# A change to a kernel

A Trainium2 kernel in raw Bass. Each change is traced through the code before it is run; then its result is given, and at the end why.

## The inputs

From the reference program:

~~~python
D_MODEL = 1024
BATCH = 1
SEQ = 512
DEPTH = 1
GRID_W = 64
CTX_LEN = 256
DN_HEADS = 4
DN_DK = 128
DN_DV = 128
DN_QK = DN_HEADS * DN_DK
DN_WIDTH = DN_HEADS * DN_DV
DN_CONV_DIM = 2 * DN_QK + DN_WIDTH
SHORT_CONV = 7
CHUNK = 64
CF_CH = 512
CF_K = 31
D_MIX = DN_WIDTH + CF_CH
OFF_Z = DN_CONV_DIM
OFF_BA = OFF_Z + DN_WIDTH
OFF_CF = OFF_BA + 4 * DN_HEADS
D_IN = OFF_CF + 2 * CF_CH
N_EXPERTS = 64
TOP_K = 6
N_GROUPS = 8
TOPK_GROUPS = 4
D_EXPERT = 256
D_SHARED = 256
ROUTED_SCALE = 2.5
MOE_BLOCK = 128
EPS = 1e-6
DEPTH_2 = 2
N_MIXERS = 2
N_RWKV = (DEPTH_2 + N_MIXERS - 1) // N_MIXERS
N_MLA = DEPTH_2 // N_MIXERS
NORM_EPS = 1e-6
RWKV_HEAD = 64
RWKV_HEADS = D_MODEL // RWKV_HEAD
DECAY_LORA = 64
ICLR_LORA = 64
GN_EPS = 64e-5
N_DIR = 2
MLA_HEADS = 16
QK_NOPE = 64
QK_ROPE = 32
V_HEAD = 64
Q_LORA = 384
KV_LORA = 256
MLA_GATE = MLA_HEADS * V_HEAD
MLA_IN = Q_LORA + KV_LORA + QK_ROPE + MLA_GATE
ROPE_THETA = 10000.0
Q_BLOCK = 128
_drawn_inputs = setup_inputs
def setup_inputs(seed=0):
    out = dict(first_inputs(seed))
    for name, value in second_inputs(seed + 1).items():
        if name != "x":
            out[name + "_2"] = value
    return out
def setup_inputs(seed=0):
    import zlib
    import numpy as np
    out = dict(_drawn_inputs(seed))
    spreads = {}
    factors = {'ctx': 3.147,
     'c_ctx': 4.871,
     'g_mix': 3.051,
     'dn_norm_g': 3.258,
     'cf_ln_g': 3.809,
     'cf_ln_b': 4.56,
     'g_final': 2.72,
     'norm_g_2': 3.564,
     'rwkv_w1_2': 8.0,
     'rwkv_w2_2': 8.0,
     'rwkv_a0_2': 8.0,
     'rwkv_k_k_2': 3.235,
     'rwkv_k_a_2': 3.672,
     'rwkv_lnx_g_2': 7.849,
     'rwkv_lnx_b_2': 8.0,
     'mla_q_norm_g_2': 8.0,
     'mla_w_qb_2': 3.534,
     'mla_kv_norm_g_2': 8.0}
    for name, (base, spread) in spreads.items():
        noise = np.random.default_rng([zlib.crc32(name.encode()), seed]).standard_normal(out[name].shape)
        drawn = base * np.exp(spread * noise) if base else spread * noise
        out[name] = jnp.asarray(drawn.astype(out[name].dtype))
    for name, factor in factors.items():
        out[name] = (out[name] * factor).astype(out[name].dtype)
    return out
~~~

## The kernel

This version passes the check below. Parts that the changes do not touch are left out, as marked.

~~~python
from contextlib import ExitStack, contextmanager
import concourse.bass as bass
from concourse import mybir
F32 = mybir.dt.float32
ALU = mybir.AluOpType
ACT = mybir.ActivationFunctionType
AX = mybir.AxisListType
P = 128
D = 1024
KD = D // P
TC, TX = 256, 512
NT = (TC + TX) // P
JC = TC // P
# ... lines 14 to 28 left out
H2 = 16
HD = 64
# ... lines 31 to 35 left out
def held(nc, stack, names):
    return {n: stack.enter_context(nc.semaphore("held_" + n)) for n in names.split()}
@contextmanager
def phase(nc, names, before=None, later=None):
# ... lines 40 to 54 left out
class Chain:
    def __init__(self, eng, sem):
        self.eng, self.sem, self.n = eng, sem, 0
    def __call__(self, ins):
        self.put(ins)
        self.wait()
    def put(self, ins):
        self.n += 1
        ins.then_inc(self.sem, 1)
    def wait(self, back=0):
        if self.n - back > 0:
            self.eng.wait_ge(self.sem, self.n - back)
# ... lines 67 to 72 left out
SLOT_COL = MIX_COL + 4 + P
# ... lines 74 to 76 left out
RC = 32
# ... lines 78 to 110 left out
        at = PAIR_COL + d * (LANE_COL - PAIR_COL) // 2
# ... lines 112 to 134 left out
    half = 16
# ... lines 136 to 139 left out
    for at in (0, 64):
# ... lines 141 to 145 left out
    at, where = 0, {}
# ... lines 147 to 158 left out
WCH = 512
RING = 3
class Stream:
    NAMES = " mw0 mw1 mw2 m_bias m_part m_evac m_added m_sum m_row "
    def __init__(self, K, S, buf, items, banks, ring=None):
        self.K, self.S, self.items, self.N = K, S, items, len(items)
        self.ring = buf("mod_ring", [P, min(RING, self.N), KD, WCH]) if ring is None else ring
        self.sums = buf("mod_sums", [P, 2, WCH])
        self.row = buf("mod_row", [2, self.N * WCH])
        self.parts, self.total = banks
        self.w_in = (S["mw0"], S["mw1"], S["mw2"])
# ... lines 170 to 173 left out
    def load(self, sp, c):
        if c >= RING:
            sp.wait_ge(self.S["m_part"], c - RING + 1)
        _, w, _, n = self.items[c]
        sp.dma_start(self.ring[:, c % RING, :, :], w.rearrange("(p k) n -> p k n", k=KD)[:, :, n * WCH:(n + 1) * WCH])\
            .then_inc(self.w_in[c % RING], 16)
# ... lines 180 to 201 left out
    def sum(self, pe, c):
        pe.wait_ge(self.S["m_added"], c + 1)
        if c:
            pe.wait_ge(self.S["m_row"], c)
        pe.matmul(self.K.bank[self.total][0:2, :], self.K.const[:, SUM_COL:SUM_COL + 2], self.sums[:, c % 2, :],
                  start=True, stop=True).then_inc(self.S["m_sum"], 1)
# ... lines 208 to 218 left out
    src = [bank[:, n * KD * 2:(n + 1) * KD * 2].rearrange("p (k r) -> p k r", r=2) for n in range(2)]
# ... lines 220 to 225 left out
        src = I[name] if name in ("c_ctx", "c_ctx_2") else I[name][0]
# ... lines 227 to 248 left out
        buf = lambda name, shape: c.enter_context(sbuf(nc, name, shape, F32))
# ... lines 250 to 252 left out
        M = Stream(K, S, buf, [(vecs[0], I["w_mod"][0], I["b_mod"][0], n) for n in range(4)], (4, 5))
# ... lines 254 to 333 left out
def norm_turn(K, tiles, gain, shift, known, ahead=None, room=()):
    nc = K.nc
    N, ctx = len(tiles), [n for n, j in enumerate(tiles) if j < JC]
# ... lines 337 to 343 left out
        turned = lambda k, r: (k // 2 + 1) * 2 if r else k + 1 + (KD if ctx else 0)
# ... lines 345 to 397 left out
MIXER_SEMS = " ".join(f"w_in{i}" for i in range(RING))
# ... lines 399 to 409 left out
        w_in = (S["w_in0"], S["w_in1"], S["w_in2"])
# ... lines 411 to 508 left out
    N, W = 2 * H1, NT * H1
# ... lines 510 to 512 left out
        buf = lambda name, shape: c.enter_context(sbuf(nc, name, shape, F32))
        M = Stream(K, S, buf, [(vecs[0], I["w_mod"][0], I["b_mod"][0], n) for n in (10, 11)], (4, 5))
# ... lines 515 to 570 left out
            def square(f):
                if f >= 1:
                    act.wait_ge(S["sq_done"], f)
                act.activation(sq[:, f, :], C[:, f, :], ACT.Square).then_inc(S["sq_done"], 1)
# ... lines 575 to 656 left out
        buf = lambda name, shape: c.enter_context(sbuf(nc, name, shape, F32))
        M = Stream(K, S, buf, [(vecs[0], I["w_mod"][0], I["b_mod"][0], n) for n in range(4, 10)], (4, 5))
# ... lines 659 to 693 left out
                dve.tensor_tensor(z[:, m, :], z[:, m, :], inv[:, :], ALU.mult).then_inc(S["normed"], 1)
# ... lines 695 to 758 left out
def delta_blocks(K, C, G, O, St, LT, IT, QE, lane_in, lane_out):
    nc = K.nc
    B = P // RC
# ... lines 762 to 765 left out
        buf = lambda name, shape: c.enter_context(sbuf(nc, "db_" + name, shape, F32))
# ... lines 767 to 771 left out
        wide = lambda q, d, j: G[q][:, d, j, :].unsqueeze(2).broadcast_to([P, H1, P])
# ... lines 773 to 927 left out
            dve.tensor_copy(lin[:, 1], w[1].rearrange("p s t -> p t s")).then_inc(S["turned"], 1)
def delta_states(K, Ktok, Vtok, G, O, St, LT, IT, QE, lane_out):
    nc = K.nc
    B, N = P // RC, NT
# ... lines 932 to 935 left out
        buf = lambda name, shape: c.enter_context(sbuf(nc, "ds_" + name, shape, F32))
        Z = buf("inverse", [P, 2, 2, H1, P])
        X, Y, nW, Vn, Kb, Bv, Kd = (buf(n, [P, 2, H1, P]) for n in ("turned", "y", "w", "v", "kb", "bv", "kd"))
        four = lambda b: b[:, :].rearrange("p (h t) -> p h t", h=H1)
        wide = lambda q, d, j: G[q][:, d, j, :].unsqueeze(2).broadcast_to([P, H1, P])
        at = lambda bank, h: bank[:, h * P:(h + 1) * P]
# ... lines 942 to 1014 left out
            def weights(i, d):
                pe.wait_ge(S["z_out"], nth(i, d))
                pe.wait_ge(S["kb_out"], nth(i, d))
                four_of(K.bank[A_[d]], Kb[:, d], Z[:, i % 2, d], S["w_mm"])
            def values(i, d):
                pe.wait_ge(S["bv_out"], nth(i, d))
                pe.wait_ge(S["w_out"], nth(i, d))
                if i:
                    pe.wait_ge(S["s_out"], nth(i - 1, d))
                    if with_output(i - 1):
                        pe.wait_ge(S["o_out"], nth(i - 1 - JC, d))
                for h in range(H1):
                    pe.matmul(at(K.bank[V_BANK[d]], h), Z[:, i % 2, d, h, :], Bv[:, d, h, :], start=True, stop=False)
                    mm = pe.matmul(at(K.bank[V_BANK[d]], h), nW[:, d, h, :], St[d][:, h, :], start=False, stop=True)
                mm.then_inc(S["v_mm"], 1)
            def state(i, d):
                pe.wait_ge(S["kd_out"], nth(i, d))
                pe.wait_ge(S["v_out"], nth(i, d))
                four_of(K.bank[S_BANK[d]], Kd[:, d], Vn[:, d], S["s_mm"])
# ... lines 1034 to 1148 left out
def output_projection(K, srcT, w, gates, tiles, first_col, L, wb, delta=None, final=None):
# ... lines 1150 to 1152 left out
        w_in = (S["wo_in0"], S["wo_in1"])
        units = [(n, j) for n in range(2) for j in tiles]
        N = len(tiles)
        xs = c.enter_context(sbuf(nc, "wo_stats", [P, 3, NT], F32))
        def square(act, i, j, junk):
            act.wait_ge(S["added"], N + i + 1)
            if i:
                act.wait_ge(S["x_sq"], i)
            act.activation(junk, K.X[:, j, :], ACT.Square, accum_out=xs[:, 0, i:i + 1]).then_inc(S["x_sq"], 1)
# ... lines 1162 to 1233 left out
            def norm(i):
                dve.wait_ge(S["x_rms"], i + 1)
                dve.reciprocal(xs[:, 2, i:i + 1], xs[:, 1, i:i + 1]).then_inc(S["x_step"], 1)
                dve.wait_ge(S["x_step"], i + 1)
                dve.wait_ge(S["g_in"], 16)
                x = K.X[:, tiles[i], :]
                dve.scalar_tensor_tensor(out=x, in0=x, scalar=xs[:, 2, i:i + 1], in1=gb[:, :],
                                         op0=ALU.mult, op1=ALU.mult).then_inc(S["normed"], 1)
# ... lines 1242 to 1249 left out
                dve.tensor_tensor(x, x, t[:, u % 2, :], ALU.add).then_inc(S["added"], 1)
# ... lines 1251 to 1271 left out
    step(dve.scalar_tensor_tensor(out=eq, in0=run, scalar=k + 0.5, in1=eq, op0=ALU.is_le, op1=ALU.mult))
    step(dve.tensor_tensor(keep, keep, eq, ALU.add))
class NextMods:
    SEMS = "vec_in vec_zero mod_silu sh_in" + Stream.NAMES
    def __init__(self, K, I, Wb, H):
        flat = Wb[:, 1:AT_ONCE, :, :].rearrange("p s w n -> p (s w n)")
        ring = flat[:, 0:RING * KD * WCH].rearrange("p (r k n) -> p r k n", r=RING, k=KD)
        at, self.H = RING * KD * WCH, H
        sums = flat[:, at:at + 2 * WCH].rearrange("p (a n) -> p a n", a=2)
        row = flat[0:2, at + 2 * WCH:at + 8 * WCH]
        self.silu = flat[:, at + 8 * WCH:at + 9 * WCH].rearrange("p (k n) -> p k n", k=KD)
        self.vec = flat[:, at + 9 * WCH:at + 9 * WCH + 4 * KD].rearrange("p (n k) -> p n k", n=4)
        place = {"mod_sums": sums, "mod_row": row}
        self.M = Stream(K, H, lambda name, shape: place[name],
                        [(self.silu, I["mod_w_2"][0], I["mod_b_2"][0], n) for n in range(6)], (4, 5), ring)
# ... lines 1287 to 1295 left out
    nc, M = K.nc, mods.M
    with ExitStack() as c, phase(nc, "mm_done sig_done v_step", R, mods.H) as (block, S):
        buf = lambda name, shape: c.enter_context(sbuf(nc, "rt_" + name, shape, F32))
# ... lines 1299 to 1372 left out
def load_expert(eng, Wb, s, srcs, sem, which=(0, 1, 2)):
    for w in which:
        eng.dma_start(Wb[:, s, w, :], srcs[w].rearrange("(p k) n -> p (k n)", p=P)).then_inc(sem, 16)
TOP_K = 6
# ... lines 1377 to 1397 left out
    M = mods.M
    with ExitStack() as c, phase(nc, names, mods.H, G) as (block, S):
        buf = lambda name, shape, dt=F32: c.enter_context(sbuf(nc, "dp_" + name, shape, dt))
# ... lines 1401 to 1406 left out
        which, ext = buf("which", [P, FURTHER // 3, NE]), buf("ext", [P, 1 + FURTHER + AHEAD])
# ... lines 1408 to 1413 left out
        rows = Hg[:, 0:2, :]
        sg, aT = buf("silu", [P, TX]), buf("act", [P, 2, TX])
        first = K.const[:, SLOT_COL:SLOT_COL + NE]
# ... lines 1417 to 1651 left out
        for W, at, n in groups:
# ... lines 1653 to 1661 left out
        for W, at, n in groups:
# ... lines 1663 to 1665 left out
RING_H, RING_X, RING_Y = 3, 2, 3
# ... lines 1667 to 1698 left out
    N = PASSES
# ... lines 1700 to 1703 left out
        got, st = ([S[f"got{n}"] for n in range(RING_H)], [S[f"st{n}"] for n in range(RING_Y)])
        Wb, Hg, XT, act_, aT, sg, yb = B
# ... lines 1706 to 1857 left out
        Wb, Hg, XT, act_, aT, sg, yb = B
        gu, dn, got, st = ([S[n + "0"], S[n + "1"]] for n in ("gu", "dn", "got", "st"))
        T_, U_, A_, Y_ = (0, 1), (2, 3), 4, (5, 6)
        at = [[2 * p + n for n in range(2)] for p in range(2)]
# ... lines 1862 to 1961 left out
def combine(K, I, acc, ys, w_of, spare, inv):
    nc = K.nc
    gate = K.gate[:, 1, :]
    LOADS = [(j, h) for j in range(JX) for h in range(2)]
    names = ("added gated ctx_in g_in sq_done rms_done v_step normed rms2_done " + " ".join(f"in{n}" for n in range(len(LOADS))))
    with ExitStack() as c, phase(nc, names) as (block, S):
        buf = lambda name, shape: c.enter_context(sbuf(nc, name, shape, F32))
        gb, junk, st = buf("gain", [P, D]), buf("junk", [P, D]), buf("stats", [P, 5, NT])
        rows = spare[:, 0:JX * TOP_K * D].rearrange("p (j k n) -> p j k n", j=JX, k=TOP_K)
# ... lines 1971 to 1983 left out
            def square(x, out, behind):
                if behind:
                    act.wait_ge(S["sq_done"], behind)
                squares[0] += 1
                act.activation(junk[:, :], x, ACT.Square, accum_out=out).then_inc(S["sq_done"], 1)
# ... lines 1989 to 2008 left out
        def _(dve):
            def norm(j):
                dve.wait_ge(S["rms_done"], j + 1)
                dve.reciprocal(st[:, 2, j:j + 1], st[:, 1, j:j + 1]).then_inc(S["v_step"], 1)
                dve.wait_ge(S["v_step"], j + 1)
                dve.wait_ge(S["g_in"], 16)
                x = K.X[:, JC + j, :]
                dve.scalar_tensor_tensor(out=x, in0=x, scalar=st[:, 2, j:j + 1], in1=gb[:, :],
                                         op0=ALU.mult, op1=ALU.mult).then_inc(S["normed"], 1)
# ... lines 2018 to 2026 left out
                dve.tensor_tensor(acc[:, j, :], acc[:, j, :], gate, ALU.mult).then_inc(S["gated"], 1)
                dve.wait_ge(S["gated"], 2 * j + 1)
                dve.tensor_tensor(K.X[:, JC + j, :], K.X[:, JC + j, :], acc[:, j, :], ALU.add).then_inc(S["gated"], 1)
# ... lines 2030 to 2034 left out
def mixture(K, I, scratch):
# ... lines 2036 to 2038 left out
    src = lambda e: tuple(a[0][bass.ds(e, 1)].rearrange("o k n -> (o k) n")
                          for a in (I["exp_w_gate"], I["exp_w_up"], I["exp_w_down"]))
    shared = (I["sh_w_gate"][0], I["sh_w_up"][0], I["sh_w_down"][0])
    with ExitStack() as c:
        sb = lambda name, shape, dt=F32, s=c: s.enter_context(sbuf(nc, name, shape, dt))
# ... lines 2044 to 2050 left out
        G = held(nc, c, GATHERED)
        spare = K.hT[:, :, :].rearrange("p k t -> p (k t)")
        acc = spare[:, 0:JX * D].rearrange("p (j n) -> p j n", j=JX)
        with ExitStack() as c2:
            rw, bias = sb("rt_w", [P, KD, NE], F32, c2), sb("rt_bias", [P, NE], F32, c2)
            R = held(nc, c2, "in_done")
# ... lines 2057 to 2065 left out
        with ExitStack() as c2:
            yb = sb("slot_out", [P, RING_Y, D], F32, c2)
            XT = spare[:, JX * D:].rearrange("p (s k t) -> p s k t", s=RING_X, k=KD)
# ... lines 2069 to 2071 left out
            B = (Wb, Hg, XT, act_, aT, sg, yb)
# ... lines 2073 to 2081 left out
V_, GATE_, N_RW = 0, 1, 2
# ... lines 2083 to 2101 left out
def rwkv_heads(K, I, rw, fm, lane_in, lane_out, Dg, bonus, tokens, H, E, wr, w2):
    nc = K.nc
    CH, CT, NC = P // RC, KD, TT // RC
# ... lines 2105 to 2109 left out
    with ExitStack() as c, phase(nc, names, H) as (block, S):
        buf = lambda name, shape: c.enter_context(sbuf(nc, "rh_" + name, shape, F32))
# ... lines 2112 to 2117 left out
        sums, C = buf("sums", [P, TT]), buf("upto", [P, NC, RC + 1])
        rows, par, sel = buf("rows", [7 * KD, P]), buf("cols", [P, 7, KD]), buf("sel", [P, KD, 2])
        flat = lambda t: t[:, :, :].rearrange("p a n -> p (a n)")
        R = flat(K.gate)[:, 0:TT]
# ... lines 2122 to 2133 left out
        before = (slice(0, RC), slice(1, RC + 1))
        st, lane_st = (S["st0"], S["st1"], S["st2"], S["st3"]), (S["lane_st0"], S["lane_st1"])
# ... lines 2136 to 2435 left out
        def _(dve):
# ... lines 2437 to 2467 left out
                dve.tensor_copy(sel[r, :, q:q + 1], par[r, RK_P, :].unsqueeze(2)).then_inc(S["sel_set"], 1)
# ... lines 2469 to 2565 left out
            for i in range(0, NT, 2):
# ... lines 2567 to 2569 left out
                for k in range(1, RC - 1):
                    n = RC - 1 - k
                    part = [a[:, 0:k * n].rearrange("p (s t) -> p s t", t=n) for a in pr]
                    for w, a in zip(wk, part):
                        lane.wait(1)
                        lane.put(dve.tensor_tensor(a, w[:, 0:k, k:k + 1].broadcast_to([P, k, n]),
                                                   w[:, k:k + 1, k + 1:RC].broadcast_to([P, k, n]), ALU.mult))
                    for w, a in zip(wk, part):
                        lane.wait(1)
                        lane.put(dve.tensor_tensor(w[:, 0:k, k + 1:RC], w[:, 0:k, k + 1:RC], a, ALU.add))
                lane.wait()
                for w in wk:
                    dve.memset(w.rearrange("p s t -> p (s t)")[:, 0::RC + 1], 1.0).then_inc(S["diag_set"], 1)
# ... lines 2583 to 2608 stand in the diff
        E_, O_ = slice(0, HD), slice(HD, P)
        ident_at, k_at, b_at = (slice(0, HD), slice(HD, P)), (slice(HD, W), slice(RC, HD)), (slice(W, P), slice(0, RC))
        ki_at, kb_at = (slice(0, W), slice(RC, P)), (slice(HD, P), slice(0, HD))
        vside = (slice(HD, HD + RC), slice(RC, HD))
        sside = (slice(HD + RC, P), slice(0, RC))
# ... lines 2614 to 2616 left out
        def _(sp):
            def load(u, half):
# ... lines 2619 to 2637 left out
            def values(u):
                j = units[u][2]
                if u < 2:
                    sp.wait_ge(S[f"clr{u}"], 1)
                else:
                    sp.wait_ge(S["y_mm"], CH // 2 * (u - 1))
                for ch in range(CH):
                    v = rw[V_, j * P + ch * RC:j * P + (ch + 1) * RC, :].rearrange("t (h n) -> t h n", n=HD)
                    for p in range(2):
                        sp.dma_start(RV[vside[p], u % 2, ch, p::2, :], v[:, p::2, :]).then_inc(v_in[u % 2], 16)
# ... lines 2648 to 2660 left out
            for u in range(N):
                load(u, 1)
                values(u)
                if u >= 2:
                    store(u - 2, CH - 1)
                if u + 1 < N:
# ... lines 2667 to 2677 stand in the diff
            pool.memset(AM[:, :, :], 0.0).then_inc(S["zeroed"], 1)
            for u in range(N):
                for half in range(2):
# ... lines 2681 to 2683 left out
                    ks = slice(4 * half, 4 * half + 4)
# ... lines 2685 to 2693 left out
                    pool.wait_ge(b_in[half], 32 * (u + 1))
                    for p, part in enumerate((E_, O_)):
                        pool.tensor_copy(KI[part, ks, :, b_at[p]], BT[part, ks, :, :]).then_inc(spread_[half], 1)
                        pool.wait_ge(spread_[half], 7 * u + 4 + p)
                    if u >= 2:
                        pool.wait_ge(S["y_mm"], CH // 2 * (u - 1))
# ... lines 2700 to 2705 stand in the diff
                pe.wait_ge(spread_[half], 7 * u + 5)
                pe.wait_ge(b_in[half], 32 * (u + 1))
                pe.wait_ge(t_in[half], 16 * CH * (u + 1))
# ... lines 2709 to 2749 left out
            def state(u, q):
# ... lines 2751 to 2778 left out
            def slot(u):
                for q in range(CH):
                    if u >= 0:
                        solve(u, q)
                    if u + 1 < N:
                        prepare(u + 1, 2 * q)
# ... lines 2785 to 2796 stand in the diff
                    carry(u + 1, CT - 1)
                if u >= 0:
                    output(u, 1, 1)
# ... lines 2800 to 2802 left out
        def _(dve):
            def scores(u, k):
# ... lines 2805 to 2825 left out
            def state(u, q):
                n = CH * u + q
                d = units[u][1]
                dve.wait_ge(S["s_mm"], n + 1)
                nu, nq = (u, q + 1) if q < CH - 1 else (u + 2, 0)
                if nu >= N:
                    nu, nq = u, 0
                ch = chunk(nu, nq)
                at = units[nu][2] * CH + ch
                for p, part in enumerate((E_, O_)):
                    dve.tensor_tensor(RV[part, u % 2, ch, p::2, :],
                                      K.bank[SB][part, :].rearrange("p (k n) -> p k n", n=HD),
                                      Dg[part, d, :, at:at + 1].broadcast_to([HD, CT, HD]), ALU.mult)\
                        .then_inc(S["s_out"], 1)
            wide = lambda part: eye[part, :].unsqueeze(1).broadcast_to([part.stop - part.start, CT * CH, HD])
            every = lambda t: t.rearrange("p k c n -> p (k c) n")
            dve.wait_ge(S["eye_in"], 16)
            dve.tensor_copy(every(RI[:, :, :, :])[:, :, RC:W], wide(slice(0, P))).then_inc(S["preset"], 1)
# ... lines 2844 to 2859 stand in the diff
                n, ch = CH * u + q, chunk(u, q)
                act.wait_ge(S["sa_mm"], n + 1)
                if n == 0:
# ... lines 2863 to 2887 left out
            act.activation(RV[:, 0, :, :, :].rearrange("p c h n -> p (c h) n"),
                           K.zeros[:, 0:HD].unsqueeze(1).broadcast_to([P, CH * H2, HD]), ACT.Copy).then_inc(S["clr0"], 1)
            for u in range(-1, N):
                for q in range(CH):
                    if u >= 0:
                        solved(u, q)
                    if u + 1 < N and q:
# ... lines 2895 to 2943 stand in the diff
                sp.dma_start(K.gate[:, r, :], gate_rows[r].partition_broadcast(P)).then_inc(S["x_in"], 16)
# ... lines 2945 to 2952 stand in the diff
        @block.gpsimd
# ... lines 2954 to 2967 stand in the diff
                    M.add_bias_of(pool, j - 1)
            M.add_bias_of(pool, NT - 1)
        @block.tensor
        def _(pe):
            def turn(j):
                pe.wait_ge(S["normed"], j + 1)
                if j:
                    pe.wait_ge(S["out_a"], j)
# ... lines 2976 to 2982 stand in the diff
                pe.wait_ge(S["out_b"], j + 1)
                if j >= 2:
# ... lines 2985 to 2999 stand in the diff
                project(j, 1)
            M.sum(pe, NT - 1)
            pe.wait_ge(S["m_row"], 4)
            columns_mm(pe, K, K.bank[0], M.row, (0, D)).then_inc(S["c_mm"], 1)
            pe.wait_ge(S["sel_set"], 1)
            pe.wait_ge(S["m_row"], M.N)
            pe.wait_ge(S["gated"], 2 * NT - 2)
            for h in range(2):
                pe.matmul(K.bank[2 + h][:, :], sel[:, 0, :], M.row[0:2, 2 * D + h * 512:2 * D + (h + 1) * 512],
# ... lines 3009 to 3021 stand in the diff
                    act.wait_ge(S["mm_done"], 2 * (j - 1))
                act.activation(oT[:, j % 2, 0:4, :], K.bank[T_[0]][:, :].rearrange("p (k t) -> p k t", t=P), ACT.Copy)\
                    .then_inc(S["out_a"], 1)
            def square(j):
                act.wait_ge(S["added"], 2 * (j + 1))
# ... lines 3027 to 3039 stand in the diff
                M.evac(act, j)
# ... lines 3041 to 3047 stand in the diff
            M.to_row(act, NT - 1)
            for n in range(NT - 2, NT):
                square(n)
            act.wait_ge(S["x_sq"], NT)
            act.activation(xs[:, 1, :], xs[:, 0, :], ACT.Sqrt, bias=K.eps[:, :], scale=1.0 / D).then_inc(S["x_rms"], 1)
            act.wait_ge(S["gated"], 2 * NT)
            for h in range(2):
                act.wait_ge(S["wide_mm"], h + 1)
                act.activation(K.gate[:, 0, h * 512:(h + 1) * 512], K.bank[2 + h][:, :], ACT.Copy).then_inc(S["wide_out"], 1)
        @block.vector
# ... lines 3058 to 3081 stand in the diff
                    dve.wait_ge(S["mm_done"], 2 * (j - 1))
                dve.tensor_copy(oT[:, j % 2, 4:8, :], K.bank[T_[1]][:, :].rearrange("p (k t) -> p k t", t=P))\
                    .then_inc(S["out_b"], 1)
            def add(j, half):
                u, n = 2 * j + half, slice(half * 512, (half + 1) * 512)
# ... lines 3087 to 3101 stand in the diff
                    copy_in(j + 1)
                if j + 2 < NT:
                    norm(j + 2)
                add(j, 1)
            dve.wait_ge(S["c_mm"], 1)
# ... lines 3107 to 3110 left out
def rwkv_layer(K, I, scratch, dbg):
    nc = K.nc
    rw, Y = scratch["rwkv"], scratch["y"]
    with ExitStack() as c:
        sb = lambda name, shape, s=c: s.enter_context(sbuf(nc, name, shape, F32))
        Dg, bonus = sb("rwkv_decay", [P, 2, KD, TT // RC]), sb("rwkv_bonus", [P, KD, NT, 2])
        fm, lane_in, lane_out = scratch["features"], scratch["lane_in"], scratch["lane_out"]
        with ExitStack() as c2:
            K.hT = sb("hT", [P, KD, TT], c2)
            E = sb("rh_exps", [P, 2, 2, TT // RC, RC + 1], c2)
            wr, w2 = sb("rh_w", [P, 2, 2 * KD * P], c2), sb("rh_w2", [P, 2, 2, P], c2)
            H = held(nc, c2, HEADS_SEMS)
            norm_turn(K, range(NT), K.next_mods[:, 0, :, :], K.next_mods[:, 1, :, :], K.inv,
# ... lines 3124 to 3131 stand in the diff
QL, KVL = 384, 256
NQ, NKV = QL // P, KVL // P
SMALL = QL + KVL + ROPE
def load_latents(I, sp, L, ws, wg):
    w = I["mla_w_in_2"][0].rearrange("(k p) n -> p k n", p=P)
    sp.dma_start(ws[:, :, :], w[:, :, 0:SMALL]).then_inc(L["w_in"], 16)
# ... lines 3138 to 3271 left out
def attention(K, I, qcT, kvT, gT, kT, oT, pool_, A, L):
    nc = K.nc
    SCALE = float(QK) ** -0.5
# ... lines 3275 to 3277 left out
    with ExitStack() as c, phase(nc, names, A) as (block, S):
# ... lines 3279 to 3314 left out
        def _(pe):
# ... lines 3316 to 3329 left out
            def values(r):
                s = r % 2
                for n, (b, j0, j1) in enumerate(((6, 0, 4), (7, 4, NT))):
                    pe.wait_ge((S["k_a_out"], S["k_b_out"])[n], 2 * (r + 1))
                    for j in range(j0, j1):
                        for k in range(NKV):
                            mm = pe.matmul(K.bank[b][:, (j - j0) * P:(j - j0 + 1) * P], kvT[:, k, j * P:(j + 1) * P],
                                           wkv[:, s, k, 1, :], start=(k == 0), stop=(k == NKV - 1))
                    mm.then_inc((S["v_a"], S["v_b"])[n], 1)
# ... lines 3339 to 3398 left out
        def _(act):
# ... lines 3400 to 3408 left out
            def values(r):
                if r >= 3:
                    act.wait_ge(S["o_mm"], r - 2)
                act.wait_ge(S["v_a"], r + 1)
                act.activation(V[:, r % 3, 0:4, :], K.bank[6][:, :].rearrange("p (j n) -> p j n", n=P), ACT.Copy)\
                    .then_inc(S["v_a_out"], 1)
                act.wait_ge(S["v_b"], r + 1)
                act.activation(V[:, r % 3, 4:NT, :], K.bank[7][:, 0:(NT - 4) * P].rearrange("p (j n) -> p j n", n=P),
                               ACT.Copy).then_inc(S["v_b_out"], 1)
# ... lines 3418 to 3421 left out
            def exponentials(q, u):
# ... lines 3423 to 3426 left out
                act.activation(Pm[:, q % 2, u, :], K.psum[:, b * 512:b * 512 + TT], ACT.Exp, bias=st[:, 1, u:u + 1],
                               scale=SCALE, accum_out=st[:, 2, u:u + 1]).then_inc(S["exp_done"], 1)
# ... lines 3429 to 3453 left out
        def _(dve):
# ... lines 3455 to 3461 left out
            def inverse(n):
# ... lines 3463 to 3532 left out
        def sb(name, shape, stack=c):
            return stack.enter_context(sbuf(nc, name, shape, F32))
# ... lines 3535 to 3580 left out
def first_model(K, I, scratch, dbg, stop):
    nc = K.nc
    cols = lambda name, n, off=0: K.colA[:, WHERE_A[name] + off:WHERE_A[name] + off + n]
    with ExitStack() as c1:
# ... lines 3585 to 3591 left out
        with ExitStack() as c:
            C = sb("conv_out", [P, NQKV, TT], c)
            ba = sb("ba", [P, NT, 16], c)
            with ExitStack() as c2:
                cfa, cfs = sb("cf_a", [P, NCF, TX], c2), sb("cf_s", [P, NCF, TX], c2)
                with ExitStack() as c3:
                    K.hT = sb("hT", [P, KD, TT], c3)
                    K.wring = sb("weights2", [P, RING, KD, WCH], c3)
                    W = held(nc, c3, MIXER_SEMS)
# ... lines 3601 to 3609 left out
            G = {n: sb("gates_" + n, [P, 2, NT, H1], c) for n in ("cumg", "beta", "bn", "egc", "ekd", "egl")}
# ... lines 3611 to 3624 left out
            with ExitStack() as c4:
                wo = sb("wo", [P, 2, KD, 512], c4)
# ... lines 3627 to 3641 left out
SCRATCH = {"rwkv": (N_RW, TT, D), "y": (2, TT, D), "h_rows": (TX, D),
           "ys": (TOP_K * TX, D), "features": (2 * NT, 4, P, D), "lane_in": (2 * NT, 64, RC * RC),
           "lane_out": (2 * NT, 64, RC * RC), "tokens": (TT, D), "gate_rows": (2, D)}
def kernel(**inputs):
# ... lines 3646 to 3657 left out
    scratch = {n: nc.dram_tensor("scratch_" + n, shape, F32, kind="Internal").ap() for n, shape in SCRATCH.items()}
# ... lines 3659 to 3661 left out
~~~

## The check

Each version is built for the chip and then run in the instruction-level simulator with its race detector on. The run must end, and the outputs must be finite and agree with the reference within bounds. A version can fail by a data race, a semaphore race, a deadlock, NaN or inf, wrong values, a read of memory that it has not written, or a refusal by the build. The simulator fills memory that was never written with NaN and refuses most reads of bytes that still belong to an earlier tile.

## Change 1, to the kernel above

~~~diff
--- before.py
+++ after.py
@@ -2583,26 +2583,107 @@
                 dve.wait_ge(S["diag_set"], i + 2)
                 leave(i)
                 leave(i + 1)
-def rwkv_scan(K, I, rw, Y, fm, lane_out, Dg):
+class Readout:
+    SEMS = ("y_st0 y_st1 in_y0 in_y1 in_bg0 in_bg1 params_in w_in x_in centred sq_done summed rms_done normed scaled "
+            "shifted")
+    def __init__(self, K, I, S, sb, rw, Y, bonus):
+        self.K, self.I, self.S, self.rw, self.Y, self.bonus = K, I, S, rw, Y, bonus
+        CH, CT = P // RC, KD
+        self.RI, self.KI = sb("rs_r_ident", [P, CT, CH, RC + HD]), sb("rs_k_ident", [P, CT, CH, P])
+        self.TB, self.AM = sb("rs_inverse", [P, H2, P]), sb("rs_am", [P, H2, P])
+        self.in_scan = [sb("rs_" + n, [P, CT, CH, RC]) for n in "abkr"]
+        self.yb = sb("rs_y", [P, 2, 512])
+        self.st = sb("ro_stats", [P, 2, 4, H2])
+        first = [sb("ro_" + n, [P, D]) for n in ("y", "y2", "bonus", "gate")]
+        second = [t[:, :, :, :].rearrange("p k c t -> p (k c t)") for t in self.in_scan]
+        self.y, self.y2, self.bon, self.gate = ([a[:, :], b] for a, b in zip(first, second))
+        ri, ki = (t[:, :, :, :].rearrange("p k c t -> p (k c t)") for t in (self.RI, self.KI))
+        tb, am = (t[:, :, :].rearrange("p h t -> p (h t)") for t in (self.TB, self.AM))
+        self.g, self.b, self.sums = ri[:, 2 * D:3 * D], am[:, 0:D], am[:, D:2 * D].rearrange("p (a n) -> p a n", a=2)
+        rows = lambda t, n: t[:, 0:n * D].rearrange("p (k n) -> p k n", n=D)
+        self.w = [(0, rows(ri, 2)), (2, rows(ki, 4)), (6, rows(tb, 2))]
+        self.in_y, self.in_bg = (S["in_y0"], S["in_y1"]), (S["in_bg0"], S["in_bg1"])
+        self.heads = lambda ap: ap.rearrange("p (h n) -> p h n", n=HD)
+        self.wide = lambda ap: ap.unsqueeze(2).broadcast_to([P, H2, HD])
+    def weights(self, k, n):
+        at, w = [e for e in self.w if e[0] <= k][-1]
+        return w[:, k - at, n]
+    def load(self, sp, j):
+        s, rows = j % 2, slice(j * P, (j + 1) * P)
+        sp.dma_start(self.y[s], self.Y[0, rows, :]).then_inc(self.in_y[s], 16)
+        sp.dma_start(self.y2[s], self.Y[1, rows, :]).then_inc(self.in_y[s], 16)
+        sp.dma_start(self.bon[s], self.rw[V_, rows, :]).then_inc(self.in_bg[s], 16)
+        sp.dma_start(self.gate[s], self.rw[GATE_, rows, :]).then_inc(self.in_bg[s], 16)
+    def load_params(self, sp):
+        sp.dma_start(self.b, self.I["rwkv_lnx_b_2"][0].partition_broadcast(P)).then_inc(self.S["params_in"], 16)
+        sp.dma_start(self.g, self.I["rwkv_lnx_g_2"][0].partition_broadcast(P)).then_inc(self.S["params_in"], 16)
+    def load_weights(self, sp):
+        src = self.I["rwkv_w_out_2"][0].rearrange("(k p) n -> p k n", p=P)
+        for at, w in self.w:
+            sp.dma_start(w, src[:, at:at + w.shape[1], :]).then_inc(self.S["w_in"], 16)
+    def values(self, pool, j):
+        pool.wait_ge(self.S["params_in"], 32)
+        pool.wait_ge(self.in_bg[j % 2], 32 * (j // 2 + 1))
+        v = self.bon[j % 2]
+        by_head = v.rearrange("p (k h n) -> p k h n", k=KD, n=HD)
+        pool.tensor_tensor(by_head, by_head, self.bonus[:, :, j, :].unsqueeze(3).broadcast_to([P, KD, 2, HD]), ALU.mult)\
+            .then_inc(self.S["scaled"], 1)
+        pool.wait_ge(self.S["scaled"], j + 1)
+        pool.tensor_tensor(v, v, self.b, ALU.add).then_inc(self.S["shifted"], 1)
+    def square(self, act, j):
+        act.wait_ge(self.S["centred"], j + 1)
+        act.activation(self.y2[j % 2], self.y[j % 2], ACT.Square).then_inc(self.S["sq_done"], 1)
+    def root(self, act, j):
+        s = j % 2
+        act.wait_ge(self.S["summed"], j + 1)
+        act.activation(self.st[:, s, 2, :], self.st[:, s, 1, :], ACT.Sqrt, bias=self.K.gneps[:, :], scale=1.0 / HD)\
+            .then_inc(self.S["rms_done"], 1)
+    def mean(self, dve, step, j):
+        s = j % 2
+        yj = self.y[s]
+        dve.wait_ge(self.in_y[s], 32 * (j // 2 + 1))
+        step(dve.tensor_tensor(yj, yj, self.y2[s], ALU.add))
+        step(dve.tensor_reduce(self.st[:, s, 0, :], self.heads(yj), AX.X, ALU.add))
+        step(dve.tensor_scalar(self.st[:, s, 0, :], self.st[:, s, 0, :], 1.0 / HD, None, ALU.mult))
+    def centre(self, dve, j):
+        s = j % 2
+        yj = self.heads(self.y[s])
+        dve.tensor_tensor(yj, yj, self.wide(self.st[:, s, 0, :]), ALU.subtract).then_inc(self.S["centred"], 1)
+    def sum(self, dve, j):
+        s = j % 2
+        dve.wait_ge(self.S["sq_done"], j + 1)
+        dve.tensor_reduce(self.st[:, s, 1, :], self.heads(self.y2[s]), AX.X, ALU.add).then_inc(self.S["summed"], 1)
+    def finish(self, dve, step, j):
+        s = j % 2
+        yj = self.y[s]
+        dve.wait_ge(self.S["rms_done"], j + 1)
+        step(dve.reciprocal(self.st[:, s, 3, :], self.st[:, s, 2, :]))
+        step(dve.tensor_tensor(self.heads(yj), self.heads(yj), self.wide(self.st[:, s, 3, :]), ALU.mult))
+        dve.wait_ge(self.S["params_in"], 32)
+        step(dve.tensor_tensor(yj, yj, self.g, ALU.mult))
+        dve.wait_ge(self.S["shifted"], j + 1)
+        step(dve.tensor_tensor(yj, yj, self.bon[s], ALU.add))
+        dve.wait_ge(self.in_bg[s], 32 * (j // 2 + 1))
+        dve.tensor_tensor(yj, yj, self.gate[s], ALU.mult).then_inc(self.S["normed"], 1)
+def rwkv_scan(K, I, rw, Y, fm, lane_out, Dg, R):
     nc = K.nc
     CH, CT = P // RC, KD
     W = RC + HD
     names = ("ra_in0 ra_in1 b_in0 b_in1 k_in0 k_in1 t_in0 t_in1 v_in0 v_in1 masks_in preset left_preset zeroed clr0 clr1 "
-             "spread0 spread1 eye_in sc_mm sc_out a_mm a_out w_mm w_out sa_mm sa_out s_mm s_out y_mm y_out y_st0 y_st1")
-    with ExitStack() as c, phase(nc, names) as (block, S):
+             "spread0 spread1 eye_in sc_mm sc_out a_mm a_out w_mm w_out sa_mm sa_out s_mm s_out y_mm y_out early")
+    with ExitStack() as c, phase(nc, names, later=R.S) as (block, S):
         buf = lambda name, shape: c.enter_context(sbuf(nc, "rs_" + name, shape, F32))
-        RI, KI = buf("r_ident", [P, CT, CH, W]), buf("k_ident", [P, CT, CH, P])
-        AT, BT, KT, RT = (buf(n, [P, CT, CH, RC]) for n in "abkr")
-        TB = buf("inverse", [P, H2, P])
+        RI, KI, TB, AM, yb = R.RI, R.KI, R.TB, R.AM, R.yb
+        AT, BT, KT, RT = R.in_scan
         LS = [K.X[:, :, :].rearrange("p j n -> p (j n)").rearrange("p (e k c n) -> p e k c n", e=2, k=CT, c=CH),
               buf("left", [P, 2, CT, CH, W])[:, :, :, :, :]]
         RV = buf("right", [P, 2, CH, H2, HD])
-        AM, W1 = buf("am", [P, H2, P]), buf("w", [P, 2, H2, P])
-        yb = buf("y", [P, 2, 512])
+        W1 = buf("w", [P, 2, H2, P])
         mk, eye = buf("masks", [P, 2, 2 * HD + RC + W]), buf("eye", [P, HD])
         pair_in = lambda n: (S[n + "0"], S[n + "1"])
-        ra_in, b_in, k_in, t_in, v_in, y_st, spread_ = (pair_in(n) for n in ("ra_in", "b_in", "k_in", "t_in",
-                                                                          "v_in", "y_st", "spread"))
+        y_st = (S["y_st0"], S["y_st1"])
+        ra_in, b_in, k_in, t_in, v_in, spread_ = (pair_in(n) for n in ("ra_in", "b_in", "k_in", "t_in",
+                                                                    "v_in", "spread"))
         units = [(i, d, SCAN_TILES[d][i]) for i in range(NT) for d in range(2)]
         N = len(units)
         chunk = lambda u, q: q if units[u][1] == 0 else CH - 1 - q
@@ -2667,11 +2748,19 @@
                     load(u + 1, 0)
                 if u:
                     store(u - 1, CH // 2 - 1)
+                if u == 8:
+                    for b in range(2):
+                        sp.wait_ge(y_st[b], 16 * 4 * 2 * JC)
+                    R.load(sp, 0)
             store(N - 2, CH - 1)
+            sp.wait_ge(S["w_mm"], 8 * N)
+            for half in range(2):
+                sp.wait_ge(spread_[half], 7 * N)
+            R.load_params(sp)
+            R.load(sp, 1)
+            R.load_weights(sp)
             store(N - 1, CH // 2 - 1)
             store(N - 1, CH - 1)
-            for b in range(2):
-                sp.wait_ge(y_st[b], 16 * 4 * N)
         @block.gpsimd
         def _(pool):
             pool.memset(TB[:, :, :], 0.0).then_inc(S["zeroed"], 1)
@@ -2700,6 +2789,8 @@
                     for p, part in enumerate((E_, O_)):
                         pool.tensor_copy(LS[u % 2][part, p, ks, :, 0:RC], RT[part, ks, :, :]).then_inc(spread_[half], 1)
                         pool.wait_ge(spread_[half], 7 * u + 6 + p)
+            for j in range(2):
+                R.values(pool, j)
         @block.tensor
         def _(pe):
             def inputs(u, half):
@@ -2785,12 +2876,15 @@
                         if q:
                             carry(u + 1, 2 * q - 1)
                     if u >= 0:
-                        state(u, q)
+                        if (u, q) != (N - 1, CH - 1):
+                            state(u, q)
                         if 0 < q < CH - 1:
                             output(u, 0, q - 1)
                     if u + 1 < N:
                         prepare(u + 1, 2 * q + 1)
                         carry(u + 1, 2 * q)
+                if u == N - 1:
+                    pe.wait_ge(S["sa_out"], 2 * CH * N)
                 if u >= 0:
                     output(u, 1, 0)
                 if u + 1 < N:
@@ -2844,16 +2938,24 @@
             for p, part in enumerate((E_, O_)):
                 dve.tensor_copy(every(KI[part, :, :, :])[:, :, ident_at[p]], wide(part)).then_inc(S["preset"], 1)
             dve.wait_ge(S["masks_in"], 16)
-            for u in range(-1, N):
+            for u in range(-1, N - 1):
                 for q in range(CH):
-                    if u + 1 < N:
-                        scores(u + 1, 2 * q)
+                    scores(u + 1, 2 * q)
                     if u >= 0 and q < CH - 1:
                         state(u, q)
-                    if u + 1 < N:
-                        scores(u + 1, 2 * q + 1)
+                    scores(u + 1, 2 * q + 1)
                     if u >= 0 and q == CH - 1:
                         state(u, q)
+            step = Chain(dve, S["early"])
+            R.mean(dve, step, 0)
+            state(N - 1, 0)
+            R.centre(dve, 0)
+            state(N - 1, 1)
+            R.sum(dve, 0)
+            state(N - 1, 2)
+            R.finish(dve, step, 0)
+            R.mean(dve, step, 1)
+            R.centre(dve, 1)
         @block.scalar
         def _(act):
             def solved(u, q):
@@ -2895,49 +2997,32 @@
                         carried(u + 1, 2 * q - 1)
                     if u + 1 < N:
                         carried(u + 1, 2 * q)
+                    if u == N - 1 and q == 1:
+                        R.square(act, 0)
                     if u >= 0 and q == 2:
                         read(u, 0)
+                    if u == N - 1 and q == 2:
+                        R.root(act, 0)
                     if u < 0 and q == 1:
                         left(1)
                 if u + 1 < N:
                     carried(u + 1, CT - 1)
                 if u >= 0:
                     read(u, 1)
-def rwkv_readout(K, I, rw, Y, bonus, tokens, gate_rows):
+def rwkv_readout(K, I, R, tokens, gate_rows):
     nc = K.nc
-    names = ("params_in w_in x_in in_y0 in_y1 in_bg0 in_bg1 scaled shifted v centred sq_done summed rms_done normed turned "
-             "out_a out_b mm_done gated added vec_in vec_zero silu_done sel_a sel_set c_mm c_out wide_mm wide_out x_sq x_rms" + Stream.NAMES)
-    with ExitStack() as c, phase(nc, names) as (block, S):
+    names = ("v turned out_a out_b mm_done gated added vec_in vec_zero silu_done sel_a sel_set c_mm c_out wide_mm wide_out x_sq x_rms" + Stream.NAMES)
+    with ExitStack() as c, phase(nc, names, R.S) as (block, S):
         buf = lambda name, shape: c.enter_context(sbuf(nc, "ro_" + name, shape, F32))
-        g, b = buf("g", [P, D]), buf("b", [P, D])
-        wb = buf("wo", [P, KD, D])
-        y, y2, bon, gate = (buf(n, [P, 2, D]) for n in ("y", "y2", "bonus", "gate"))
-        st = buf("stats", [P, 2, 4, H2])
         oT = buf("oT", [P, 2, KD, P])
-        t = buf("gated", [P, 2, 512])
-        heads = lambda ap: ap.rearrange("p (h n) -> p h n", n=HD)
-        wide = lambda ap: ap.unsqueeze(2).broadcast_to([P, H2, HD])
-        in_y, in_bg = (S["in_y0"], S["in_y1"]), (S["in_bg0"], S["in_bg1"])
+        y, y2, t = R.y, R.y2, R.yb
         vec, silu, sel = buf("mod_vec", [P, 4, KD]), buf("mod_silu", [P, KD, 64]), buf("row_selector", [2, 2, P])
-        M = Stream(K, S, buf, [(silu, I["mod_w_2"][1], I["mod_b_2"][1], n) for n in range(6)], (6, 7))
+        M = Stream(K, S, lambda name, shape: R.sums if name == "mod_sums" else buf(name, shape), [(silu, I["mod_w_2"][1], I["mod_b_2"][1], n) for n in range(6)], (6, 7))
         T_, M_ = (0, 1), ((2, 3), (4, 5))
         xs = buf("token_stats", [P, 2, NT])
         @block.sync
         def _(sp):
-            def load(j):
-                s, rows = j % 2, slice(j * P, (j + 1) * P)
-                if j >= 2:
-                    sp.wait_ge(S["turned"], j - 1)
-                sp.dma_start(y[:, s, :], Y[0, rows, :]).then_inc(in_y[s], 16)
-                sp.dma_start(y2[:, s, :], Y[1, rows, :]).then_inc(in_y[s], 16)
-                sp.dma_start(bon[:, s, :], rw[V_, rows, :]).then_inc(in_bg[s], 16)
-                sp.dma_start(gate[:, s, :], rw[GATE_, rows, :]).then_inc(in_bg[s], 16)
             vectors_in(sp, I, vec, S["vec_in"])
-            load(0)
-            sp.dma_start(g[:, :], I["rwkv_lnx_g_2"][0].partition_broadcast(P)).then_inc(S["params_in"], 16)
-            sp.dma_start(b[:, :], I["rwkv_lnx_b_2"][0].partition_broadcast(P)).then_inc(S["params_in"], 16)
-            load(1)
-            sp.dma_start(wb[:, :, :], I["rwkv_w_out_2"][0].rearrange("(k p) n -> p k n", p=P)).then_inc(S["w_in"], 16)
             M.load(sp, 0)
             sp.dma_start(K.X[:, :, :], tokens.rearrange("(j p) n -> p j n", p=P)).then_inc(S["x_in"], 16)
             for r in range(2):
@@ -2945,8 +3030,11 @@
             M.load_bias(sp)
             M.load(sp, 1)
             M.load(sp, 2)
+            for b in range(2):
+                sp.wait_ge(S[f"y_st{b}"], 16 * 4 * 2 * NT)
             for j in range(2, NT):
-                load(j)
+                sp.wait_ge(S["turned"], j - 1)
+                R.load(sp, j)
                 if j < 5:
                     M.load(sp, j + 1)
             sp.wait_ge(S["x_in"], 48)
@@ -2954,14 +3042,9 @@
         def _(pool):
             pool.memset(silu[:, :, :], 0.0).then_inc(S["vec_zero"], 1)
             broadcast_rows(pool, sel, (S["sel_a"], S["sel_set"]))
-            pool.wait_ge(S["params_in"], 32)
             for j in range(NT):
-                pool.wait_ge(in_bg[j % 2], 32 * (j // 2 + 1))
-                v = bon[:, j % 2, :]
-                pool.tensor_tensor(v.rearrange("p (k h n) -> p k h n", k=KD, n=HD), v.rearrange("p (k h n) -> p k h n", k=KD, n=HD),
-                                   bonus[:, :, j, :].unsqueeze(3).broadcast_to([P, KD, 2, HD]), ALU.mult).then_inc(S["scaled"], 1)
-                pool.wait_ge(S["scaled"], j + 1)
-                pool.tensor_tensor(v, v, b[:, :], ALU.add).then_inc(S["shifted"], 1)
+                if j >= 2:
+                    R.values(pool, j)
                 if j == 1:
                     pool.wait_ge(S["m_bias"], 16 * M.N)
                 if j:
@@ -2976,7 +3059,7 @@
                     pe.wait_ge(S["out_b"], j)
                 for k in range(KD):
                     tr = pe.transpose(K.bank[T_[k // 4]][:, (k % 4) * P:(k % 4 + 1) * P],
-                                      y[:, j % 2, k * P:(k + 1) * P], K.ident)
+                                      y[j % 2][:, k * P:(k + 1) * P], K.ident)
                 tr.then_inc(S["turned"], 1)
             def project(j, half):
                 pe.wait_ge(S["out_a"], j + 1)
@@ -2985,15 +3068,16 @@
                     pe.wait_ge(S["gated"], 2 * (j - 2) + half + 1)
                 for k in range(KD):
                     mm = pe.matmul(K.bank[M_[j % 2][half]][:, :], oT[:, j % 2, k, :],
-                                   wb[:, k, half * 512:(half + 1) * 512], start=(k == 0), stop=(k == KD - 1))
+                                   R.weights(k, slice(half * 512, (half + 1) * 512)), start=(k == 0), stop=(k == KD - 1))
                 mm.then_inc(S["mm_done"], 1)
-            pe.wait_ge(S["silu_done"], 1)
             turn(0)
-            pe.wait_ge(S["w_in"], 16)
+            pe.wait_ge(S["w_in"], 16 * len(R.w))
             for j in range(NT):
                 project(j, 0)
                 if j + 1 < NT:
                     turn(j + 1)
+                if j == 0:
+                    pe.wait_ge(S["silu_done"], 1)
                 M.part(pe, j)
                 if j:
                     M.sum(pe, j - 1)
@@ -3009,13 +3093,6 @@
                           start=True, stop=True).then_inc(S["wide_mm"], 1)
         @block.scalar
         def _(act):
-            def norm(j):
-                s = j % 2
-                act.wait_ge(S["centred"], j + 1)
-                act.activation(y2[:, s, :], y[:, s, :], ACT.Square).then_inc(S["sq_done"], 1)
-                act.wait_ge(S["summed"], j + 1)
-                act.activation(st[:, s, 2, :], st[:, s, 1, :], ACT.Sqrt, bias=K.gneps[:, :], scale=1.0 / HD)\
-                    .then_inc(S["rms_done"], 1)
             def copy_in(j):
                 act.wait_ge(S["turned"], j + 1)
                 if j >= 2:
@@ -3027,13 +3104,13 @@
                 act.wait_ge(S["normed"], NT)
                 if j:
                     act.wait_ge(S["x_sq"], j)
-                act.activation(y2[:, 0, :], K.X[:, j, :], ACT.Square, accum_out=xs[:, 0, j:j + 1]).then_inc(S["x_sq"], 1)
+                act.activation(y2[0], K.X[:, j, :], ACT.Square, accum_out=xs[:, 0, j:j + 1]).then_inc(S["x_sq"], 1)
             act.wait_ge(S["vec_in"], 64)
             act.wait_ge(S["vec_zero"], 1)
             act.activation(silu[:, :, 0:2], vec[:, 2:4, :].rearrange("p r k -> p k r"), ACT.Silu).then_inc(S["silu_done"], 1)
-            norm(0)
+            R.square(act, 1)
             copy_in(0)
-            norm(1)
+            R.root(act, 1)
             for j in range(NT):
                 if j + 1 < NT:
                     copy_in(j + 1)
@@ -3041,7 +3118,8 @@
                 if j:
                     M.to_row(act, j - 1)
                 if j + 2 < NT:
-                    norm(j + 2)
+                    R.square(act, j + 2)
+                    R.root(act, j + 2)
                 if j == NT - 1:
                     for n in range(NT - 2):
                         square(n)
@@ -3058,24 +3136,10 @@
         def _(dve):
             step = Chain(dve, S["v"])
             def norm(j):
-                s = j % 2
-                yj = y[:, s, :]
-                dve.wait_ge(in_y[s], 32 * (j // 2 + 1))
-                step(dve.tensor_tensor(yj, yj, y2[:, s, :], ALU.add))
-                step(dve.tensor_reduce(st[:, s, 0, :], heads(yj), AX.X, ALU.add))
-                step(dve.tensor_scalar(st[:, s, 0, :], st[:, s, 0, :], 1.0 / HD, None, ALU.mult))
-                dve.tensor_tensor(heads(yj), heads(yj), wide(st[:, s, 0, :]), ALU.subtract).then_inc(S["centred"], 1)
-                dve.wait_ge(S["sq_done"], j + 1)
-                dve.tensor_reduce(st[:, s, 1, :], heads(y2[:, s, :]), AX.X, ALU.add).then_inc(S["summed"], 1)
-                dve.wait_ge(S["rms_done"], j + 1)
-                step(dve.reciprocal(st[:, s, 3, :], st[:, s, 2, :]))
-                step(dve.tensor_tensor(heads(yj), heads(yj), wide(st[:, s, 3, :]), ALU.mult))
-                dve.wait_ge(S["params_in"], 32)
-                step(dve.tensor_tensor(yj, yj, g[:, :], ALU.mult))
-                dve.wait_ge(S["shifted"], j + 1)
-                step(dve.tensor_tensor(yj, yj, bon[:, s, :], ALU.add))
-                dve.wait_ge(in_bg[s], 32 * (j // 2 + 1))
-                dve.tensor_tensor(yj, yj, gate[:, s, :], ALU.mult).then_inc(S["normed"], 1)
+                R.mean(dve, step, j)
+                R.centre(dve, j)
+                R.sum(dve, j)
+                R.finish(dve, step, j)
             def copy_in(j):
                 dve.wait_ge(S["turned"], j + 1)
                 if j >= 2:
@@ -3087,15 +3151,17 @@
                 dve.wait_ge(S["mm_done"], u + 1)
                 if u == 0:
                     dve.wait_ge(S["x_in"], 48)
+                    for b in range(2):
+                        dve.wait_ge(S[f"y_st{b}"], 16 * 4 * 2 * NT)
                 if u >= 2:
                     dve.wait_ge(S["added"], u - 1)
                 dve.tensor_tensor(t[:, half, :], K.bank[M_[j % 2][half]][:, :], K.gate[:, 0 if j >= JC else 1, n], ALU.mult)\
                     .then_inc(S["gated"], 1)
                 dve.wait_ge(S["gated"], u + 1)
                 dve.tensor_tensor(K.X[:, j, n], K.X[:, j, n], t[:, half, :], ALU.add).then_inc(S["added"], 1)
-            norm(0)
+            R.sum(dve, 1)
             copy_in(0)
-            norm(1)
+            R.finish(dve, step, 1)
             for j in range(NT):
                 add(j, 0)
                 if j + 1 < NT:
@@ -3124,8 +3190,9 @@
                       ahead=lambda sp: load_heads(I, sp, H, E, wr, w2))
             dump(K, dbg, "hh0", K.hT[:, :, :])
             rwkv_heads(K, I, rw, fm, lane_in, lane_out, Dg, bonus, scratch["tokens"], H, E, wr, w2)
-        rwkv_scan(K, I, rw, Y, fm, lane_out, Dg)
-        rwkv_readout(K, I, rw, Y, bonus, scratch["tokens"], scratch["gate_rows"])
+        R = Readout(K, I, held(nc, c, Readout.SEMS), sb, rw, Y, bonus)
+        rwkv_scan(K, I, rw, Y, fm, lane_out, Dg, R)
+        rwkv_readout(K, I, R, scratch["tokens"], scratch["gate_rows"])
     dump(K, dbg, "xx0", K.X[:, :, :])
 NOPE, ROPE = 64, 32
 QK = NOPE + ROPE
~~~

### Trace

1. Hunks in order.
 - New class `Readout` owns `RI`, `KI`, `TB`, `AM`, the four `in_scan` tiles, `yb`, `st` and four new [P, D] tiles. Slot 1 of y, y2, bonus and gate aliases the scan's a, b, k, r tiles. Weights, `g`, `b` and `sums` alias RI, KI, TB and AM.
 - `rwkv_scan` takes its buffers from R, holds `y_st` and the readout semaphores past the phase, and adds `early`.
 - SP loads tile 0 at `u == 8`, and loads parameters, tile 1 and weights near the end. Its final `y_st` waits go.
 - Pool adds `R.values` for j = 0, 1.
 - PE drops `state(N-1, CH-1)` and adds a wait on `sa_out`.
 - DVE drops the same state and interleaves tile 0 and part of tile 1. ACT adds `square(0)` and `root(0)`.
 - `rwkv_readout` starts from tile 1's sum, moves the silu wait, and waits on `y_st` before later loads and before `t`.

2. Do the aliases fit? CT = 8, CH = 4, RC = 32, so each `in_scan` tile has 1024 = D elements. RI has 8·4·96 = 3D: weights 0..1 in 0:2D, `g` in 2D:3D. KI has 4D, weights 2..5. TB has 2D, weights 6..7. AM has 2D: `b`, then `sums` as [2, 512]. `weights(5)` picks entry 2, index 3; `weights(6)` picks entry 6, index 0. Three DMAs raise `w_in` to 48, and PE waits `16 * len(R.w)` = 48. No ranges overlap.

3. Space. Scan tiles in KiB: RI 12, KI 16, in_scan 16, TB 8, left 24, right 32, AM 8, W1 16, yb 4, masks and eye 2.25, new tiles 16, stats 0.5: about 154.8. The old readout held about 152 (weights 32, four double tiles 32, ring 48, row 12, g and b 8, oT 8, t 4, sums 4, small ones). The new readout is about the same. So the peak of this region rises about 3 KiB; the resident total is not printed, and no overflow can be derived.

4. Does the load at u = 8 read unfinished Y? The wait is `16 * 4 * 2 * JC` = 256 per `y_st`, four units of 64 each; units 0..3 are i = 0, 1 in both directions. By then stores of later units are issued too, and the DMA page warns that increments of several in-flight DMAs can fill one count. `yb` has one slot per half, so a later store of that half can be issued only after ACT refills the slot, which must follow the earlier store's landing. The wait in `read` is left out, but without it `yb` would race in the passing version. `SCAN_TILES` is not printed; `delta_states` treats i below JC as having no output in both directions, which fits context tiles coming first. Tiles 0 and 1 are then complete in both directions.

5. Are the scan tiles free when SP overwrites them? SP waits `w_mm` ≥ 8·N = 96 and each `spread_` ≥ 7·N = 84. `carry` runs k = 0..7 per unit, so 96 is the last carry of unit 11. PE completes matmuls in program order, so the prepares before it are finished too. RI, KI, TB and AM have a single slot while unit u+1 is prepared during `slot(u)`; solve and output of unit u use the two-slot W1, LS and RV, as far as the indexing shows. The pool copies `KI[...] <- BT` and `LS[...] <- RT` are counted by `spread_`, seven per half and unit. DVE's masked scores precede the carries that consume them. The bodies of `prepare`, `carry` and `solve` are left out, yet a solve(11) reading TB would already be reading a slot being refilled in earlier slots. The overwrite is ordered.

6. Can the last slot deadlock?
 - DVE: `mean(0)` needs `in_y0` = 32, issued at u = 8 of SP with no dependence on this DVE point. Then state(11,0), `centre(0)` (centred 1), state(11,1).
 - ACT at u = 11: solved(11,0), solved(11,1), which needs state(11,0) done, then `square(0)` with centred 1 met; sq_done becomes 1.
 - DVE `sum(0)` takes it, summed 1, then state(11,2).
 - ACT q = 2: solved(11,2) needs only state(11,1); `read(11,0)` needs PE output for steps 0 and 1, issued at q = 1, 2; `root(0)` needs summed 1.
 - PE solve(11,3) needs state(11,2), which DVE reaches after `sum(0)` without waiting for root.
 - `finish(0)` needs rms_done 1, params 32, shifted 1. SP's parameters wait only on carries and pool copies; store(10, 3) before them needs unit 10's output alone.
 - Pool `values(0)` comes after its last copy, and `values(1)` needs `in_bg1` = 32.
 No cycle remains.

7. Is the dropped state safe? For (11,3), `nu` = 13 ≥ N, so the write went back to chunk 0 of the same unit and fed nothing. The PE state also ordered the last outputs behind `sa_out`; the new `pe.wait_ge(S["sa_out"], 2 * CH * N)` = 96 replaces it. The two increments per step are left out; `s_out`, which uses the same two partition parts, does increment twice. Were it one per step the wait could never be met, but the two `sside` parts point to two.

8. In-place chains of tile 0 and 1. In `mean` each op passes through `step`, which waits for completion, so the same-engine read-after-write that the Trainium skill's VectorE page calls unsafe is closed. `centre` is followed by a reader through centred, sq_done, summed, rms_done. Pool's second op waits `scaled` ≥ j+1. y2[0] is written by ACT only after `mean(0)` consumed it; ACT rewrites y2[1] in the next phase, after centred 2. The gate multiply increments normed after the previous `step` waited.

9. Counters across the phase: centred 2, sq_done 1, summed 1, rms_done 1, normed 1, shifted 2. Readout: ACT `square(1)` waits centred 2, giving sq_done 2; DVE `sum(1)` waits 2, giving summed 2. ACT `copy_in(0)` needs turned 1, and PE `turn(0)` has normed 1 already. `root(1)` waits 2 and `finish(1)` gives normed 2 for `turn(1)`. Middle trip j = 2: load after turned 1, `in_y0` target 64, shifted 3. Last j = 5: `in_y1` target 96, normed 6. All agree, provided `phase(later=...)` keeps these semaphores; its body is left out, but `mixture`'s `mods.H` goes from fourth argument to the next phase's third in the same way.

10. Removed waits. The old end-of-scan `y_st` wait covered Y for later loads and `yb`. Now SP waits `16 * 4 * 2 * NT` = 768 before loading j = 2, and DVE waits 768 before the first write of `t`, which is `yb`. Tile 2's slot 0 load waits turned 1, which follows normed 1, so every y, y2, bonus and gate reader of tile 0 is done. The silu wait still precedes `M.part(pe, 0)`, the first reader of silu. `square` writing `y2[0]` waits normed 6.

11. Legality. Pool touches only SBUF tiles; all new operands are SBUF views of whole partitions; names `rs_*` and `ro_*` do not repeat. `R.sums` is sliced as `[:, c % 2, :]`, like the buffer it replaces.

12. Weighing. No fault was found on the printed lines. The riskiest new access is SP's overwriting of RI, KI, TB, AM and the input tiles during the last unit; it is closed by `sp.wait_ge(S["w_mm"], 8 * N)` with the `spread_` waits. Remaining doubt lies in the unprinted solve and output bodies, then in the scan order of tiles. The forecast is that the version passes.

Verdict before the run: it passes the check (chance of passing: 82 in 100).

### Result

The version passed the check. It also gave the right result on a Trainium2 chip.

## Why change 1 passed

A near version failed with a data race:

~~~text
RaceCondition: Single-core race (core 0)
WRITE(rs_right_1) without proper synchronization with prior op READ(rs_right_1) which is PE instruction #8382, but this WRITE is only synchronized with PE instructions through #8379.
Prior Instruction I-20653 :  PE Matmult out=[dt.float32@psum_set+265728:[[4096, 32], [1, 64]]] in=[dt.float32@rs_right_1_set+4096:[[8192, 128], [1, 64]], dt.float32@rs_left_1_set:[[6144, 128], [1, 32]]] start_tensor_calc=True stop_tensor_calc=True tile_size=(128, 32) tile_position=(0, 64) 
[cut]
~~~

From that version to this one:

~~~diff
--- before.py
+++ after.py
@@ -2884,4 +2884,6 @@
                         prepare(u + 1, 2 * q + 1)
                         carry(u + 1, 2 * q)
+                if u == N - 1:
+                    pe.wait_ge(S["sa_out"], 2 * CH * N)
                 if u >= 0:
                     output(u, 1, 0)
~~~

The near version breaks at the end of unit 11. The change drops the last state step on PE: `if (u, q) != (N - 1, CH - 1): state(u, q)`. What then keeps the final output matmuls behind ACT's last solved values is `pe.wait_ge(S["sa_out"], 2 * CH * N)`, that is 2·4·12 = 96.

The near version differs only by lacking that wait. Its message names a PE read of `rs_right_1` at +4096. A slot of `RV` holds 4·16·64 = 4096 elements, so this is slot 1, chunk 0. Unit 11 has d = 1, and `chunk` gives `CH - 1 - q`, so chunk 0 belongs to q = 3, the last step. The read's 32 stationary columns come from the left tile's start, where Pool copies `RT`: likely an `output(11, 1, ...)` matmul. The writer is not named; likely it is ACT's solved(11, 3). Program order on PE does not order it against ACT, so the output could read before the solved values land.

The rule comes from the message and the Trainium skill's overview: engines synchronise only through semaphores. That the dropped `state` itself waited on `sa_out` is likely, its body being left out.

The trace in hindsight. The forecast was right. Step 7 decided it: it named the new `sa_out` wait as the replacement for the dropped state step, which the near version's run bears out. One false detail there: "the write went back to chunk 0 of the same unit". With `nq` = 0 and d = 1, `chunk(11, 0)` is 3; chunk 0 is the last step's. Its comparison is loose too: the printed `s_out` increments go over `E_` and `O_`, which are not the `sside` parts. Steps 3 and 9 recount correctly. Step 4 (scan tile order, the wait in `read`), step 5 (bodies of `prepare`, `carry`, `solve`), step 7 (two `sa_out` increments per step) and step 9 (`phase(later=...)`) rested partly on left-out lines. The clean run settles that the 96 is reached, that the semaphores survive the phase, that space suffices, and that the checker finds no race in the early loads.

To carry over. When a step whose result nobody needs is removed from one engine's stream, check which waits it carried for later instructions on that engine, here the outputs reading what ACT writes, and that a wait for the last increment takes their place.
